# A change to a kernel

A Trainium2 kernel in Tile. Each change is traced through the code before it is run; then its result is given, and at the end why.

## The inputs

From the reference program:

~~~python
D_MODEL = 1024
BATCH = 1
SEQ = 1024
DEPTH = 1
CHUNK = 64
HEAD_DIM = 64
N_HEADS_A = 8
N_HEADS_B = 8
D_A = N_HEADS_A * HEAD_DIM
D_B = N_HEADS_B * HEAD_DIM
D_MIX = D_A + D_B
N_LEFT_CHUNKS = 8
BAND_CHUNKS = N_LEFT_CHUNKS + 1
REL_CLIP = 128
Q_BLOCK = 128
D_FF = 2816
CONV_WIDTH = 3
LN_EPS = 1e-5
DEEPNORM_ALPHA = (2.0 * DEPTH) ** 0.25
DEEPNORM_BETA = (8.0 * DEPTH) ** -0.25
PROJ_COLS = 3 * D_A + N_HEADS_A + 3 * D_B
SPLITS = (D_A, 2 * D_A, 3 * D_A, 3 * D_A + N_HEADS_A,
          3 * D_A + N_HEADS_A + D_B, 3 * D_A + N_HEADS_A + 2 * D_B)
GRID_W = 64
CTX_LEN = 256
N_MIXERS = 3
EPS = 1e-6
D_FF_2 = 4 * D_MODEL
N_DIRS = 2
GLA_HEADS = 4
GLA_DK = D_MODEL // 2
GLA_DV = D_MODEL
GLA_HK = GLA_DK // GLA_HEADS
GLA_HV = GLA_DV // GLA_HEADS
GLA_IN = 2 * GLA_DK + 2 * GLA_DV
GLA_GATE_RANK = 16
GLA_TAU = 16.0
GLA_CHUNK = 64
MLSTM_HEADS = 4
MLSTM_INNER = 2 * D_MODEL
MLSTM_HD = MLSTM_INNER // MLSTM_HEADS
MLSTM_QKV_BLOCK = 4
MLSTM_CONV = 4
MLSTM_CHUNK = 64
def setup_inputs(seed=0):
    out = dict(first_inputs(seed))
    for name, value in second_inputs(seed + 1).items():
        if name != "x":
            out[name + "_2"] = value
    return out
def setup_inputs(seed=0):
    import zlib
    import numpy as np
    out = dict(_drawn_inputs(seed))
    spreads = {}
    factors = {'rel_bias': 5.62,
     'conv_b': 5.966,
     'ctx_2': 3.249,
     'c_ctx_2': 5.108,
     'ada_b_2': 3.26,
     'norm1_g_2': 7.005,
     'norm2_g_2': 19.476,
     'gla_b_a_2': 5.903,
     'gla_g_head_2': 8.0,
     'final_g_2': 7.728}
    for name, (base, spread) in spreads.items():
        noise = np.random.default_rng([zlib.crc32(name.encode()), seed]).standard_normal(out[name].shape)
        drawn = base * np.exp(spread * noise) if base else spread * noise
        out[name] = jnp.asarray(drawn.astype(out[name].dtype))
    for name, factor in factors.items():
        out[name] = (out[name] * factor).astype(out[name].dtype)
    return out
~~~

## The kernel

This version passes the check below. Parts that the changes do not touch are left out, as marked.

~~~python
from collections import deque
from contextlib import ExitStack
import numpy as np
import concourse.bass as bass
import concourse.tile as tile
from concourse import mybir
from concourse.masks import make_identity
F32 = mybir.dt.float32
F32R = mybir.dt.float32r
BF16 = mybir.dt.bfloat16
AF = mybir.ActivationFunctionType
ALU = mybir.AluOpType
PSUM = bass.MemoryType.PSUM
P = 128
D = 1024
T = 1024
NT = T // P
KD = D // P
BIG = 3.0e38
LN_EPS = 1e-5
EPS = 1e-6
ALPHA = 2.0 ** 0.25
DFF = 2816
NCH = DFF // P
NMLP = 4096 // P
LAG = 2
CTXSHARE = 60000
CTXL = 256
HV = 256
QSC = 128.0 ** -0.5
TAU = 16.0
def drain(gen):
    for _ in gen:
        pass
def merge(gens):
    live = [[g, float(total), 0.0] for g, total in gens]
    while live:
        s = min(live, key=lambda e: e[2] / e[1])
        try:
            s[2] += next(s[0]) or 1.0
        except StopIteration:
            live.remove(s)
def build(tc, I, out, dbg=None, stop=None):
    nc = tc.nc
    PE, ACT, DVE, POOL, SP = nc.tensor, nc.scalar, nc.vector, nc.gpsimd, nc.sync
    ctx = ExitStack()
    def pool(stack, name, bufs, **kw):
        return stack.enter_context(tc.tile_pool(name=name, bufs=bufs, **kw))
# ... lines 49 to 52 left out
    banks = {}
    def set_banks(st, n, plan):
        banks.clear()
        for tag, (width, bufs, uses) in plan.items():
            pl = pool(st, f"ps{n}{tag}", bufs, space=PSUM)
            for u in uses.split():
                banks[u] = (pl, tag, 512 * width)
    def acc(use, n=512):
        pl, tag, width = banks[use]
        return pl.tile([P, width], F32, tag=tag, name=use)[:, 0:n]
    ident = const.tile([P, P], F32, name="ident")
    ones = const.tile([P, 1], F32, name="ones")
    mhalf = const.tile([P, 1], F32, name="mhalf")
    POOL.memset(mhalf, -0.5)
    hi = actp.tile([P, KD, T], F32R, name="act_hi")
    lo = actp.tile([P, KD, T], F32R, name="act_lo")
    def split(raw, h, l, scale=None):
        if scale is None:
            ACT.copy(h, raw)
            DVE.tensor_tensor(out=l, in0=raw, in1=h, op=ALU.subtract)
        else:
            ACT.activation(h, raw, AF.Identity, scale=scale)
            DVE.scalar_tensor_tensor(out=l, in0=raw, scalar=scale, in1=h, op0=ALU.mult, op1=ALU.subtract)
    def wlist(name):
        a = I[name]
        n = int(np.prod(a.shape[:-2]))
        if len(a.shape) == 4:
            a = a.rearrange("a b p n -> (a b) p n")
        return [a[i] for i in range(n)]
    def w_get(ap):
        n = ap.shape[-1]
        r = rawp.tile([P, n], F32, tag="raw", name="raw")
        SP.dma_start(out=r, in_=ap)
        h = wp.tile([P, n], F32R, tag="wh", name="wh")
        l = wp.tile([P, n], F32R, tag="wl", name="wl")
        split(r, h, l)
        return h, l
    def mm3(o, ah, al, bh, bl, first, last):
        PE.matmul(out=o, lhsT=ah, rhs=bh, start=first, stop=False)
        PE.matmul(out=o, lhsT=ah, rhs=bl, start=False, stop=False)
        PE.matmul(out=o, lhsT=al, rhs=bh, start=False, stop=last)
    vec = {n: const.tile([P, 8], F32, name=f"v_{n}") for n in ("gs1", "sh1", "gsc", "shc", "gs2", "sh2")}
    ng = const.tile([P, 2, 8], F32, name="ng")
    adab = const.tile([P, 6, 8], F32, name="adab")
    ghead = const.tile([P, 8], F32, name="ghead")
    cs = const.tile([P, 16], F32, name="cs")
    convc = const.tile([P, 2 * NCH, 4], F32, name="convc")
    SP.dma_start(out=convc, in_=I["conv"])
    SP.dma_start(out=ng, in_=I["norms"])
    SP.dma_start(out=adab, in_=I["ada_b_p"])
    SP.dma_start(out=ghead, in_=I["ghead"])
    SP.dma_start(out=cs, in_=I["cs"])
    m2d = tc.dram_tile([P, D], F32, name="m2d")
    m5d = tc.dram_tile([P, D], F32, name="m5d")
    def ada(v, c0, n, ar, ac):
        accs = [ac.tile([P, n], F32, tag="acc", name="ada_acc")]
        if v < 2:
            accs.append(ac.tile([P, n], F32, tag="acc2", name="ada_acc2"))
        for k in range(KD):
            w = ar.tile([P, n], F32, tag="w", name="ada_w")
            SP.dma_start(out=w, in_=I["ada_w"][2 * v + c0 // 512, k][:, c0 % 512:c0 % 512 + n])
            for i, a in enumerate(accs):
                s = cs[:, 8 * i + k:8 * i + k + 1]
                if k == 0:
                    DVE.tensor_scalar(out=a, in0=w, scalar1=s, scalar2=None, op0=ALU.mult)
                else:
                    DVE.scalar_tensor_tensor(out=a, in0=w, scalar=s, in1=a, op0=ALU.mult, op1=ALU.add)
            yield 1
        if v in (2, 5):
            psum = acc("ada", n)
            PE.matmul(out=psum, lhsT=ones.to_broadcast([P, P]), rhs=accs[0], start=True, stop=True)
            o = ac.tile([P, n], F32, tag="acc2", name="ada_o")
            cols = slice(c0, c0 + n)
            SP.dma_start(out=o, in_=I["ada_b"][v:v + 1, cols].to_broadcast([P, n]))
            DVE.tensor_tensor(out=o, in0=o, in1=psum, op=ALU.add)
            SP.dma_start(out=(m2d if v == 2 else m5d)[:, cols], in_=o)
        else:
            hs = slice(c0 // P, (c0 + n) // P)
            for i, a in enumerate(accs):
                psum = acc("ada", n // P)
                for j in range(n // P):
                    PE.matmul(out=psum[:, j:j + 1], lhsT=a[:, j * P:j * P + P], rhs=ones, start=True, stop=True)
                d = vec[{0: ("sh1", "shc"), 1: ("gs1", "gsc"), 3: ("sh2",), 4: ("gs2",)}[v][i]][:, hs]
                DVE.tensor_tensor(out=d, in0=psum, in1=adab[:, v, hs], op=ALU.add)
                if v in (1, 4):
                    DVE.scalar_tensor_tensor(out=d, in0=d, scalar=1.0, in1=ng[:, 0 if v == 1 else 1, hs], op0=ALU.add, op1=ALU.mult)
        yield 1
    ydram = [tc.dram_tile([P, T], F32, name=f"ydram{p}") for p in range(6)]
    def attention_phase():
        st = ExitStack()
        set_banks(st, "a", {"S": (1, 3, "S"), "tp": (1, 2, "ptp ada"), "mm": (1, 2, "proj"), "y": (1, 1, "y")})
        vp = pool(st, "vp", 1)
        qkp = pool(st, "qk", 2)
        pp = pool(st, "pp", 4)
        ptp = pool(st, "pt", 4)
        bp = pool(st, "bp", 2)
        yp = pool(st, "yp", 1)
        sm = pool(st, "sm", 4)
        f1 = pool(st, "f1", 1)
        ar = pool(st, "ar0", 2)
        Wqk, Wv = wlist("wqk"), wlist("wv")
        Wv0 = wlist("wv0")
        pair = {}
        V = [None] * NT
        def q_out(p, half, psum):
            X0, X1 = pair[p][:2]
            c = slice(half * 512, half * 512 + 512)
            a, b = slice(0, 64), slice(64, 128)
            ACT.activation(X0[a, c], psum[a], AF.Copy, scale=-0.125)
            ACT.activation(X1[b, c], psum[b], AF.Copy, scale=-0.125)
            DVE.scalar_tensor_tensor(out=X0[b, c], in0=psum[a], scalar=-0.125, in1=X0[a, c], op0=ALU.mult, op1=ALU.subtract)
            DVE.scalar_tensor_tensor(out=X1[a, c], in0=psum[b], scalar=-0.125, in1=X1[b, c], op0=ALU.mult, op1=ALU.subtract)
        def k_out(p, half, psum):
            Y0, Y1, Dk = pair[p][2:]
            c = slice(half * 512, half * 512 + 512)
            a, b = slice(0, 64), slice(64, 128)
            ACT.copy(Dk[:, c], psum)
            DVE.tensor_copy(out=Y0[b, c], in_=Dk[a, c])
            DVE.tensor_copy(out=Y1[a, c], in_=Dk[b, c])
            DVE.tensor_tensor(out=Y0[a, c], in0=psum[a], in1=Dk[a, c], op=ALU.subtract)
            DVE.tensor_tensor(out=Y1[b, c], in0=psum[b], in1=Dk[b, c], op=ALU.subtract)
        def alloc_pair(p):
            pair[p] = [qkp.tile([P, T], F32R, tag=n, name=n) for n in ("X0", "X1", "Y0", "Y1", "Dk")]
        def qk_proj(p):
            alloc_pair(p)
            for n, which in enumerate((q_out, k_out)):
                wh, wl = w_get(Wqk[2 * p + n])
                for half in range(2):
                    c = slice(half * 512, half * 512 + 512)
                    psum = acc("proj")
                    for k in range(KD):
                        kc = slice(k * P, k * P + P)
                        mm3(psum, wh[:, kc], wl[:, kc], hi[:, k, c], lo[:, k, c], k == 0, k == KD - 1)
                        if k % 2 == 1:
                            yield 1300
                    which(p, half, psum)
        zt = f1.tile([P, NT * 8], F32, name="zt")
        def v_proj(g):
            w2 = [w_get(Wv0[i] if g == 0 else Wv[2 * g - 2 + i]) for i in range(2)]
            n = 264 if g == 0 else 256
            for t in range(NT):
                tc_ = slice(t * P, t * P + P)
                psum = acc("proj", n)
                for k in range(KD):
                    wh, wl = w2[k // 4]
                    kc = slice((k % 4) * n, (k % 4) * n + n)
                    PE.matmul(out=psum, lhsT=hi[:, k, tc_], rhs=wh[:, kc], start=(k == 0), stop=False)
                    PE.matmul(out=psum, lhsT=hi[:, k, tc_], rhs=wl[:, kc], start=False, stop=False)
                    PE.matmul(out=psum, lhsT=lo[:, k, tc_], rhs=wh[:, kc], start=False, stop=(k == KD - 1))
                v = vp.tile([P, 4, 2, 64], F32R, tag=f"v{t}", name=f"v{t}")
                V[t] = v
                pv = psum[:, 0:256].rearrange("p (h d) -> p h d", h=4)
                ACT.copy(v[:, :, 0, :], pv)
                DVE.tensor_tensor(out=v[:, :, 1, :], in0=pv, in1=v[:, :, 0, :], op=ALU.subtract)
                if g == 0:
                    ACT.copy(zt[:, t * 8:t * 8 + 8], psum[:, 256:264])
                yield 2600
        alloc_pair(0)
        (qh, ql), (kh, kl) = w_get(Wqk[0]), w_get(Wqk[1])
        pq, pk = [acc("proj") for _ in range(2)], [acc("ptp") for _ in range(2)]
        for k in range(KD):
            r = pp.tile([P, T], F32, tag="P", name="xraw")
# ... lines 215 to 221 left out
        identb = f1.tile([P, P], BF16, name="identb")
        maskb = f1.tile([P, P], BF16, name="maskb")
        make_identity(nc, ident)
        DVE.tensor_copy(out=identb, in_=ident)
        POOL.memset(maskb, 0.0)
        POOL.affine_select(out=maskb, in_=maskb, pattern=[[-1, P]], compare_op=ALU.is_ge, fill=BIG, base=0, channel_multiplier=1)
        POOL.memset(ones, 1.0)
        sel8 = f1.tile([64, 8], F32R, name="sel8")
        selt = f1.tile([64, 8], F32, name="selt")
        DVE.tensor_copy(out=selt, in_=ident[0:64, 0:8])
        DVE.tensor_copy(out=selt[32:64], in_=ident[32:64, 32:40])
        DVE.tensor_copy(out=sel8, in_=selt)
        bf = f1.tile([8, 1], F32, name="bf")
        SP.dma_start(out=bf, in_=I["b_forget"])
# ... lines 236 to 238 left out
        cums = f1.tile([64, T], F32R, name="cums")
        def forget_sums():
            fa = pp.tile([P, T], F32, tag="P", name="fa")[0:8]
            fb = pp.tile([P, T], F32, tag="P", name="fb")[0:8]
            POOL.memset(cums.bitcast(F32), 0.0)
            for half in range(2):
                c = slice(half * 512, half * 512 + 512)
# ... lines 246 to 250 left out
                ACT.activation(fa[:, c], z8, AF.Abs, bias=bf)
                DVE.tensor_scalar(out=fb[:, c], in0=z8, scalar1=bf, scalar2=0.0, op0=ALU.add, op1=ALU.min)
            ACT.activation(fa, fa, AF.Exp, scale=-1.0)
            ACT.activation(fa, fa, AF.Ln, bias=1.0)
            DVE.tensor_tensor(out=fb, in0=fb, in1=fa, op=ALU.subtract)
            DVE.tensor_tensor_scan(out=fa, data0=ones[0:8].to_broadcast([8, T]), data1=fb, initial=0.0, op0=ALU.mult, op1=ALU.add)
            ACT.copy(cums[0:8], fa)
            DVE.tensor_tensor(out=cums[32:40], in0=fa, in1=cums[0:8], op=ALU.subtract)
        bias = {}
        def make_bias(h):
            bt = bp.tile([P, T], F32, tag="bias", name="bias")
            if h >= 8:
                for half in range(2):
                    c = slice(half * 512, half * 512 + 512)
                    psum = acc("S")
                    PE.matmul(out=psum, lhsT=sel8[:, h - 8:h - 7].to_broadcast([64, P]), rhs=cums[:, c], start=True, stop=True)
                    ACT.copy(bt[:, c], psum)
            else:
                SP.dma_start(out=bt[:, 0:640], in_=I["relb"][h])
                POOL.tensor_scalar(out=bt[:, 0:640], in0=bt[:, 0:640], scalar1=-1.0, scalar2=None, op0=ALU.mult)
                POOL.memset(bt[0:64, 576:640], BIG)
                POOL.memset(bt[64:128, 0:64], BIG)
            bias[h] = bt
        ytile = {}
        Pt = {}
        yacc = {}
        def keys(h, t):
            return 0 if h >= 8 else max(0, t - 4)
        def stage_qk(h, j, i):
            t = 2 * j + i
            X0, X1, Y0, Y1, Dk = pair[h // 2]
            X, Y = (X0, Y0) if h % 2 == 0 else (X1, Y1)
            rows = slice(0, 64) if h % 2 == 0 else slice(64, 128)
            k0 = keys(h, t)
            W = (t + 1 - k0) * P
            tq = slice(t * P, t * P + P)
            Pm = pp.tile([P, T], F32, tag="P", name="P")
            mx = sm.tile([P, 4], F32, tag="mx", name="mx")
            b0 = 0 if h >= 8 else 640 - W
            cuts = [0, W] if W <= 512 else [0, P * ((W // P + 1) // 2), W]
            for n, (c0, c1) in enumerate(zip(cuts, cuts[1:])):
                S = acc("S", c1 - c0)
                kc = slice(k0 * P + c0, k0 * P + c1)
                PE.matmul(out=S, lhsT=X[:, tq], rhs=Y[:, kc], start=True, stop=False)
                diag = h >= 8 and c1 == W
                PE.matmul(out=S, lhsT=X[rows, tq], rhs=Dk[rows, kc], start=False, stop=not diag)
                if diag:
                    PE.matmul(out=S[:, c1 - c0 - P:c1 - c0], lhsT=identb, rhs=maskb, start=False, stop=True)
                DVE.tensor_tensor_reduce(out=Pm[:, c0:c1], in0=S, in1=bias[h][:, b0 + c0:b0 + c1], scale=1.0,
                                         scalar=BIG if n == 0 else mx[:, 3:4], op0=ALU.add, op1=ALU.min,
                                         accum_out=mx[:, 0:1] if c1 == W else mx[:, 3:4])
            ACT.activation(Pm[:, 0:W], Pm[:, 0:W], AF.Exp, bias=mx[:, 0:1], scale=-1.0, accum_out=mx[:, 1:2])
            DVE.reciprocal(out=mx[:, 2:3], in_=mx[:, 1:2])
            POOL.tensor_scalar(out=Pm[:, 0:W], in0=Pm[:, 0:W], scalar1=mx[:, 2:3], scalar2=0.0, op0=ALU.mult, op1=ALU.add)
            Pt[h, t] = Pm
        def items(h, j):
            t0, t1 = 2 * j, 2 * j + 1
            a0, a1 = keys(h, t0), keys(h, t1)
            full = [kb for kb in range(min(a0, a1), t1 + 1) if a0 <= kb <= t0 and a1 <= kb <= t1]
            part = [(kb, 0) for kb in range(a0, t0 + 1) if kb not in full]
            part += [(kb, 1) for kb in range(a1, t1 + 1) if kb not in full]
            grans, cur, used = [], [], 0
            for kb, qs in [(kb, (0, 1)) for kb in full] + [(kb, (i,)) for kb, i in part]:
                n = P * len(qs)
                if used + n > 512:
                    grans.append((cur, used))
                    cur, used = [], 0
                cur.append((kb, qs, used))
                used += n
            grans.append((cur, used))
            return grans
        def stage_t(h, j, gran):
            cur, used = gran
            tp = acc("ptp")
            for kb, qs, off in cur:
                for n, i in enumerate(qs):
                    t = 2 * j + i
                    kk = (kb - keys(h, t)) * P
                    PE.transpose(out=tp[:, off + n * P:off + n * P + P], in_=Pt[h, t][:, kk:kk + P], identity=ident)
            ph = ptp.tile([P, 512], F32R, tag="ph", name="ph")
            pl = ptp.tile([P, 512], F32R, tag="pl", name="pl")
            ACT.copy(ph[:, 0:used], tp[:, 0:used])
            DVE.tensor_tensor(out=pl[:, 0:used], in0=tp[:, 0:used], in1=ph[:, 0:used], op=ALU.subtract)
            return ph, pl
        def stage_pv(h, j, gran, pt, first, last):
            if first:
                yacc[h, j] = acc("y", 256)
            yps = yacc[h, j]
            cur, used = gran
            for n, (kb, qs, off) in enumerate(cur):
                lhsT = V[kb][:, h % 4].rearrange("p a d -> p (a d)")
                w = P * len(qs)
                o = yps[:, qs[0] * P:qs[0] * P + w]
                for m, part in enumerate(pt):
                    PE.matmul(out=o, lhsT=lhsT, rhs=part[:, off:off + w], start=(first and n == 0 and m == 0),
                              stop=(last and n == len(cur) - 1 and m == 1))
        def stage_y(h, j):
            yps = yacc.pop((h, j))
            p = h // 2
            if p not in ytile:
                ytile[p] = yp.tile([P, T], F32, tag="y", name="y")
            tmp = sm.tile([64, 256], F32, tag="ytmp", name="ytmp", bufs=2)
            ACT.copy(tmp, yps[64:128])
            r = (h % 2) * 64
            DVE.tensor_tensor(out=ytile[p][r:r + 64, j * 256:j * 256 + 256], in0=yps[0:64], in1=tmp, op=ALU.add)
            if h % 2 == 1 and j == 3 and p < 6:
                SP.dma_start(out=ydram[p], in_=ytile[p])
        vdone = [0]
        feed = [iter(())]
        def need_v(n):
            while vdone[0] < n:
                next(feed[0])
        pend = deque()
        def pv_next():
            cur, g, pt, first, last = pend.popleft()
            need_v(8 * (cur[0] // 4) + 2 * cur[1] + 2)
            stage_pv(*cur, g, pt, first, last)
            if last:
                stage_y(*cur)
        def attn(pairs):
            units = [(h, j) for p in pairs for h in (2 * p, 2 * p + 1) for j in range(4)]
            for n in range(len(units) + 1):
                nxt = units[n] if n < len(units) else None
                cur = units[n - 1] if n else None
                grans = items(*cur) if cur else []
                if nxt:
                    if nxt[1] == 0:
                        make_bias(nxt[0])
                    stage_qk(nxt[0], nxt[1], 0)
                    yield 150 * (2 * nxt[1] + 1)
                for gi, g in enumerate(grans):
                    pt = stage_t(*cur, g)
                    pend.append((cur, g, pt, gi == 0, gi == len(grans) - 1))
                    if gi == 0 and nxt:
                        stage_qk(nxt[0], nxt[1], 1)
                    yield 450
                    if len(pend) > LAG:
                        pv_next()
                    yield 450
                if not cur and nxt:
                    stage_qk(nxt[0], nxt[1], 1)
            while pend:
                pv_next()
                yield 450
        def attn_cost(p):
            return sum(900 * len(items(h, j)) + 150 * (2 * j + 1) for h in (2 * p, 2 * p + 1) for j in range(4)) + 450 * LAG
        def projections(p):
            if p % 2 == 0:
                for c in v_proj(p // 2):
                    vdone[0] += 1
                    yield c
                if p == 0:
                    forget_sums()
            if p < 7:
                yield from qk_proj(p + 1)
        def modulation():
            ACT.activation(cs, cs, AF.Silu)
            for v in range(2):
                for c in range(0, D, 256):
                    yield from ada(v, c, 256, ar, f1)
        mod = modulation()
        def some(gen, n):
            for _ in range(n):
                try:
                    yield next(gen)
                except StopIteration:
                    return
        def split_y(p):
            if p < 6:
                y = pp.tile([P, T], F32, tag="P", name="yl")
                SP.dma_start(out=y, in_=ydram[p])
            else:
                y = ytile[p]
            kk = (p + 4) % 8
            split(y, hi[:, kk, :], lo[:, kk, :])
        for p in range(8):
            feed[0] = projections(p)
            merge([(some(mod, 13), 13), (attn([p]), attn_cost(p)), (feed[0], 20800 * ((p % 2 == 0) + (p < 7)) + 1)])
            if p == 6 and stop != "attn":
                split_y(6)
        if stop != "attn":
            for p in (0, 1, 2, 3, 4, 5, 7):
                split_y(p)
        return st, ytile
    st, ytile = attention_phase()
    if stop == "attn":
        for p in range(6):
            r = rawp.tile([P, T], F32, tag="raw", name="raw")
            SP.dma_start(out=r, in_=ydram[p])
            SP.dma_start(out=dbg["y"][(p + 4) % 8], in_=r)
        for p in (6, 7):
            SP.dma_start(out=dbg["y"][(p + 4) % 8], in_=ytile[p])
        st.close()
        ctx.close()
# ... lines 445 to 447 left out
    res = [resp.tile([P, D], F32, name=f"res{t}") for t in range(NT)]
# ... lines 449 to 452 left out
    def toks(t):
        return slice(t * P, t * P + P)
    def rstd_of(v, eps, scale=1.0):
        t = small.tile([P, 2], F32, tag="rstd", name="rstd")
        DVE.tensor_scalar(out=t[:, 0:1], in0=v, scalar1=scale, scalar2=eps, op0=ALU.mult, op1=ALU.add)
        POOL.tensor_tensor(out=t[:, 1:2], in0=t[:, 0:1], in1=mhalf, op=ALU.pow)
        return t[:, 1:2]
    def sums():
        return small.tile([P, 6], F32, tag="mv", name="mv")
    def layer_norm(r, mv, g, b, junk):
        DVE.tensor_scalar(out=mv[:, 2:3], in0=mv[:, 0:1], scalar1=mv[:, 1:2], scalar2=-1.0 / D, op0=ALU.add, op1=ALU.mult)
        ACT.activation(junk, r, AF.Square, bias=mv[:, 2:3], accum_out=mv[:, 3:4])
        rs = rstd_of(mv[:, 3:4], LN_EPS, 1.0 / D)
        POOL.tensor_scalar(out=r, in0=r, scalar1=mv[:, 2:3], scalar2=rs, op0=ALU.add, op1=ALU.mult)
        DVE.tensor_tensor(out=r, in0=r, in1=g, op=ALU.mult)
        DVE.tensor_tensor(out=r, in0=r, in1=b, op=ALU.add)
    def add_sum(o, a, b, s):
        DVE.tensor_tensor_reduce(out=o, in0=a, in1=b, scale=1.0, scalar=0.0, op0=ALU.add, op1=ALU.add, accum_out=s)
    def rms_of(r, junk, eps=EPS, n=D):
        ss = small.tile([P, 1], F32, tag="ss", name="ss")
        ACT.activation(junk, r, AF.Square, accum_out=ss)
        return rstd_of(ss, eps, 1.0 / n)
    def transposed(src, t, hi_t=None, lo_t=None, full=None, scale=None, shift=None, use="xtp"):
        hi_t = hi if hi_t is None else hi_t
        lo_t = lo if lo_t is None else lo_t
        for b in range(2):
            tp = acc(use)
            for j in range(4):
                k = 4 * b + j
                PE.transpose(out=tp[:, j * P:j * P + P], in_=src[:, k * P:k * P + P], identity=ident)
            o = tp.rearrange("p (k t) -> p k t", k=4)
            if full is not None:
                for j in range(4):
                    k = 4 * b + j
                    ACT.activation(full[:, k, :], tp[:, j * P:j * P + P], AF.Identity, bias=shift[:, k:k + 1], scale=scale[:, k:k + 1])
                o = full[:, 4 * b:4 * b + 4, :]
            h = hi_t[:, 4 * b:4 * b + 4, toks(t)]
            if full is None:
                ACT.copy(h, o)
            else:
                POOL.tensor_scalar(out=h, in0=o, scalar1=1.0, scalar2=0.0, op0=ALU.mult, op1=ALU.add)
            DVE.tensor_tensor(out=lo_t[:, 4 * b:4 * b + 4, toks(t)], in0=o, in1=h, op=ALU.subtract)
    def bcast(dst, name, row=0):
        a = I[name]
        SP.dma_start(out=dst, in_=a[row:row + 1, :].to_broadcast([P, D]))
    def square_product(wname, done, scale=None, st=None):
        wo = pool(st, "wo", 8)
        W = I[wname]
        for half in range(2):
            ws = []
            for k in range(KD):
                r = rawp.tile([P, 512], F32, tag="raw", name="raw")
                SP.dma_start(out=r, in_=W[k, half])
                h = wo.tile([P, 512], F32R, tag="h", name="woh")
                l = wo.tile([P, 512], F32R, tag="l", name="wol")
                split(r, h, l, None if scale is None else scale[:, k:k + 1])
                ws.append((h, l))
            for t in range(NT):
# ... lines 511 to 513 left out
                done(t, half, psum)
                yield 5200
    gc = gt = ge = gv = gs = gS = None
    a2s = ba = None
    Wg, Wgv, Wgr = wlist("g_qk"), wlist("g_v"), wlist("g_r")
    Wgv0 = wlist("g_v0")
    def gate_weights():
        nonlocal a2s, ba
        a2s = gc.tile([96, 2, 512], F32R, name="a2s")
        ba = gc.tile([P, 8], F32, name="ba")
        SP.dma_start(out=ba, in_=I["b_a"])
        r2 = rawp.tile([96, 2, 512], F32, tag="raw", name="a2raw")
        for i in range(3):
            SP.dma_start(out=r2[32 * i:32 * i + 32], in_=I["a2"])
        ACT.copy(a2s, r2)
        DVE.tensor_tensor(out=a2s[32:64], in0=r2[32:64], in1=a2s[32:64], op=ALU.subtract)
    def low_rank(hs, ht, c0, n):
        c = slice(c0, c0 + n)
        psum = acc("hps", n)[0:32]
        for t in range(n // P):
            PE.transpose(out=psum[:, toks(t)], in_=ht[c0 // P + t], identity=ident)
        ACT.copy(hs[0:32, c], psum)
        ACT.copy(hs[32:64, c], psum)
        DVE.tensor_tensor(out=hs[64:96, c], in0=psum, in1=hs[0:32, c], op=ALU.subtract)
    def gates(hs, h, c0, n, e, with_q):
# ... lines 539 to 541 left out
        for d in range(2):
# ... lines 543 to 545 left out
            t1 = gt.tile([P, n], F32, tag="t1", name="t1")
            t2 = gt.tile([P, n], F32, tag="t2", name="t2")
            ACT.activation(t1, z, AF.Abs, bias=b)
            ACT.activation(t1, t1, AF.Exp, scale=-1.0)
            DVE.tensor_scalar(out=t2, in0=z, scalar1=b, scalar2=0.0, op0=ALU.add, op1=ALU.min)
            t12.append((t1, t2))
        for t1, t2 in t12:
            ACT.activation(t1, t1, AF.Ln, bias=1.0)
        for d, (t1, t2) in enumerate(t12):
            DVE.tensor_tensor(out=t2, in0=t2, in1=t1, op=ALU.subtract)
            for t in range(m):
                DVE.tensor_tensor_scan(out=t1[:, toks(t)], data0=ones.to_broadcast([P, P]), data1=t2[:, toks(t)], initial=0.0, op0=ALU.mult, op1=ALU.add)
            t3 = t1.rearrange("p (t s) -> p t s", s=P)
            DVE.tensor_copy(out=e[d][:, 2, ts], in_=t3[:, :, 63])
# ... lines 560 to 564 left out
            if with_q:
                q = ge.tile([P, n], F32, tag="q", name="eq")
                ACT.activation(q, t1, AF.Exp, scale=1.0 / TAU)
                eq.append(q)
            k = ge.tile([P, n], F32, tag="k", name="ek")
# ... lines 570 to 572 left out
    def tile_factors(e, nt):
        for d in range(2):
            if d == 0:
                DVE.tensor_tensor(out=e[d][:, 2, 0:nt - 1], in0=e[d][:, 0, 1:nt], in1=e[d][:, 1, 0:nt - 1], op=ALU.mult)
            else:
                DVE.tensor_tensor(out=e[d][:, 2, 1:nt], in0=e[d][:, 0, 1:nt], in1=e[d][:, 1, 0:nt - 1], op=ALU.mult)
    def decays():
        return [gs.tile([P, 4, NT], F32, tag=f"e{d}", name="e") for d in range(2)]
    def feature_product(w, ah, al, N):
        wh, wl = w_get(w)
        for c0 in range(0, N, 512):
            c = slice(c0, min(N, c0 + 512))
            psum = acc("fp", c.stop - c0)
            for k in range(KD):
                kc = slice(k * P, k * P + P)
                mm3(psum, wh[:, kc], wl[:, kc], ah[:, k, c], al[:, k, c], k == 0, k == KD - 1)
            yield c0 // 512, psum
    def token_product(w2, ah, al, nt, n=HV):
        w2 = [w_get(w) for w in w2]
        for t in range(nt):
            psum = acc("tokp", n)
            for k in range(KD):
                wh, wl = w2[k // 4]
                kc = slice((k % 4) * n, (k % 4) * n + n)
                PE.matmul(out=psum, lhsT=ah[:, k, toks(t)], rhs=wh[:, kc], start=(k == 0), stop=False)
                PE.matmul(out=psum, lhsT=ah[:, k, toks(t)], rhs=wl[:, kc], start=False, stop=False)
                PE.matmul(out=psum, lhsT=al[:, k, toks(t)], rhs=wh[:, kc], start=False, stop=(k == KD - 1))
            yield t, psum
    def k_tokens(kt):
        tp = acc("ktp", P)
        PE.transpose(out=tp, in_=kt, identity=ident)
        k = gs.tile([P, P], F32, tag="ktok", name="ktok")
        ACT.copy(k, tp)
        return k
    def state_sum(kt, v):
        k = k_tokens(kt)
        psum = acc("dS", HV)
        PE.matmul(out=psum, lhsT=k, rhs=v, start=True, stop=True)
        return psum
    def order(d, nt):
        return list(range(nt)) if d == 0 else list(range(nt - 1, -1, -1))
    def context(st):
# ... lines 615 to 618 left out
        ch = gc.tile([P, KD, CTXL], F32R, name="ctx_h")
        cl = gc.tile([P, KD, CTXL], F32R, name="ctx_l")
        hs = gc.tile([96, CTXL], F32R, name="ctx_hs")
        for t in range(2):
# ... lines 623 to 626 left out
            transposed(x, t, ch, cl, f.rearrange("p (k t) -> p k t", k=KD), vec["gsc"], vec["shc"], use="ctp")
            yield 900
        ht = [gc.tile([P, 32], F32, name=f"ctx_ht{t}") for t in range(2)]
        for h in range(4):
            v = []
            def values():
                for t, psum in token_product(Wgv[2 * h:2 * h + 2] if h else Wgv0, ch, cl, 2, HV if h else HV + 32):
                    v.append(gv.tile([P, HV], F32, tag="v", name="vctx"))
                    ACT.copy(v[t], psum[:, 0:HV])
                    if h == 0:
                        ACT.copy(ht[t], psum[:, HV:HV + 32])
                    yield 2600
            if h == 0:
                yield from values()
                low_rank(hs, ht, 0, CTXL)
            e = decays()
            _, ek = gates(hs, h, 0, CTXL, e, False)
            tile_factors(e, 2)
            yield 300
            for _, psum in feature_product(Wg[2 * h + 1], ch, cl, CTXL):
                for d in range(2):
                    DVE.tensor_tensor(out=ek[d], in0=psum, in1=ek[d], op=ALU.mult)
                yield 2600
            if h:
                yield from values()
            for d in range(2):
                a, b = order(d, 2)
                s = gS.tile([P, HV], F32, tag="S", name="S0")
# ... lines 655 to 658 left out
                p1 = state_sum(ek[d][:, toks(b)], v[b])
                DVE.tensor_tensor(out=s, in0=p1, in1=s, op=ALU.add)
                DVE.tensor_scalar(out=s, in0=s, scalar1=fin, scalar2=None, op0=ALU.mult)
                SP.dma_start(out=s0d[2 * h + d], in_=s)
                yield 1100
    def mixed():
        st = ExitStack()
        set_banks(st, "m", {"sq": (1, 3, "sq"), "tp": (1, 2, "xtp"), "c": (1, 2, "z hps fp tokp"), "ct": (1, 1, "ctp ktp dS")})
        aux = pool(st, "aux", 1)
        aux2 = pool(st, "aux2", 2)
        g, b = aux.tile([P, D], F32, name="ln1g"), aux.tile([P, D], F32, name="ln1b")
        bcast(g, "ln1_g")
        bcast(b, "ln1_b")
        junk = aux.tile([P, D], BF16, name="junk")
        mv = {}
        def done(t, half, psum):
            c = slice(half * 512, half * 512 + 512)
            x = aux2.tile([P, 512], F32, tag="x", name="xres")
            SP.dma_start(out=x, in_=I["x"][toks(t), c])
            POOL.tensor_scalar(out=x, in0=x, scalar1=ALPHA, scalar2=0.0, op0=ALU.mult, op1=ALU.add)
            if half == 0:
                mv[t] = aux.tile([P, 6], F32, name=f"mv{t}")
            add_sum(res[t][:, c], psum, x, mv[t][:, half:half + 1])
            if half == 1:
                layer_norm(res[t], mv[t], g, b, junk)
                transposed(res[t], t)
        merge([(square_product("w_out", done, st=st), 83200), (context(st), CTXSHARE)])
        st.close()
    mixed()
    def dump_res(key):
        for t in range(NT):
            SP.dma_start(out=dbg[key][toks(t), :], in_=res[t])
        ctx.close()
    if stop == "x1":
        return dump_res("x1")
    def up(w, name):
        wh, wl = w_get(w)
        psum = acc("up", T)
        for half in range(2):
            c = slice(half * 512, half * 512 + 512)
            for k in range(KD):
                kc = slice(k * P, k * P + P)
                mm3(psum[:, c], wh[:, kc], wl[:, kc], hi[:, k, c], lo[:, k, c], k == 0, k == KD - 1)
        return psum
    def down(chs, g, wds, wdr, wdp, evac, tile_outer):
        def load(ch, half):
            r = wdr.tile([P, 512], F32, tag="r", name="wdraw")
            SP.dma_start(out=r, in_=wds[2 * ch + half])
            h = wdp.tile([P, 512], F32R, tag="h", name="wdh")
            l = wdp.tile([P, 512], F32R, tag="l", name="wdl")
            split(r, h, l)
            return h, l
        def one(t, half, ws):
            psum = acc("down")
            for n, ch in enumerate(chs):
                gh, gl = g[ch]
                mm3(psum, gh[:, toks(t)], gl[:, toks(t)], *ws[n], n == 0, n == len(chs) - 1)
            evac(t, half, psum)
        if tile_outer:
            ws = [[load(ch, half) for ch in chs] for half in range(2)]
            for t in range(NT):
                for half in range(2):
                    one(t, half, ws[half])
                yield t
        else:
            for half in range(2):
                ws = [load(ch, half) for ch in chs]
                for t in range(NT):
                    one(t, half, ws)
                yield half
    def ffn():
        st = ExitStack()
        set_banks(st, "f", {"mm": (1, 2, "down"), "tp": (1, 2, "xtp ada"), "big": (2, 2, "up tokp")})
        wdp = pool(st, "wdp", 6)
        ar = pool(st, "ar", 2)
        ac = pool(st, "ac", 1)
        gp = pool(st, "gp", 4)
        wdr = pool(st, "wdr", 2)
        cp = pool(st, "cp", 2)
        Wu, Wd = wlist("w_up"), wlist("w_down")
        groups = [list(range(i, min(i + 3, NCH))) for i in range(1, NCH, 3)]
        groups = [[0]] + groups
        def conv(psum, i, tag):
            o = cp.tile([P, T], F32, tag=tag, name="conv")
            c = convc[:, i, :]
            ACT.activation(o, psum, AF.Identity, scale=c[:, 2:3], bias=c[:, 3:4])
            DVE.scalar_tensor_tensor(out=o[:, 1:T], in0=psum[:, 0:T - 1], scalar=c[:, 1:2], in1=o[:, 1:T], op0=ALU.mult, op1=ALU.add)
            DVE.scalar_tensor_tensor(out=o[:, 2:T], in0=psum[:, 0:T - 2], scalar=c[:, 0:1], in1=o[:, 2:T], op0=ALU.mult, op1=ALU.add)
            return o
        def evac(n):
            def f(t, half, psum):
                r = res[t][:, half * 512:half * 512 + 512]
                if n == 0:
                    DVE.scalar_tensor_tensor(out=r, in0=r, scalar=ALPHA, in1=psum, op0=ALU.mult, op1=ALU.add)
                elif n < len(groups) - 1:
                    DVE.tensor_tensor(out=r, in0=r, in1=psum, op=ALU.add)
                else:
                    if half == 0:
                        mv[t] = sums()
                    add_sum(r, psum, r, mv[t][:, half:half + 1])
                    if half == 1:
                        norm2(t)
# ... lines 761 to 764 left out
        def norm2(t):
            if not gb:
                gb.extend(gp.tile([P, D], F32, tag=c, name=f"ln2{c}") for c in ("gh", "gl"))
                bcast(gb[0], "ln2_g")
                bcast(gb[1], "ln2_b")
                junk.append(wdr.tile([P, D], BF16, tag="r", name="junk"))
            layer_norm(res[t], mv[t], *gb, junk[0])
            if stop != "x2":
                SP.dma_start(out=x2d[t], in_=res[t])
        def norm1(t):
            xn = cp.tile([P, D], F32, tag="cg", name="xn")
            rs = rms_of(res[t], junk[0])
            POOL.tensor_scalar(out=xn, in0=res[t], scalar1=rs, scalar2=0.0, op0=ALU.mult, op1=ALU.add)
            full = cp.tile([P, KD, P], F32, tag="cv", name="full")
            transposed(xn, t, full=full, scale=vec["gs1"], shift=vec["sh1"])
        def first_values():
            for t, psum in token_product(Wgv0, hi, lo, NT, HV + 32):
                ACT.copy(v0[t], psum[:, 0:HV])
                ACT.copy(ht[t], psum[:, HV:HV + 32])
                yield
        def modulation():
            for v in range(2, 6):
                for c in range(0, D, 256):
                    yield from ada(v, c, 256, ar, ac)
        mod = modulation()
        def gated(ch):
            for _ in range(7):
                next(mod, None)
            cv = conv(up(Wu[2 * ch], "uv"), 2 * ch, "cv")
            cg = conv(up(Wu[2 * ch + 1], "ug"), 2 * ch + 1, "cg")
            ACT.activation(cg, cg, AF.Gelu_apprx_tanh)
            DVE.tensor_tensor(out=cv, in0=cv, in1=cg, op=ALU.mult)
            return cv
        def halved(cv):
            o = gp.tile([P, T], F32R, tag="gh", name="gh"), gp.tile([P, T], F32R, tag="gl", name="gl")
            split(cv, *o)
            return o
        prev = iter(())
        for n, chs in enumerate(groups):
            last = n == len(groups) - 1
            g = {ch: halved(gated(ch)) for ch in (chs[:1] if last else chs)}
            if last:
                wait = {ch: gated(ch) for ch in chs[1:]}
                drain(prev)
                g.update({ch: halved(cv) for ch, cv in wait.items()})
            prev = down(chs, g, Wd, wdr, wdp, evac(n), last)
            if not last:
# ... lines 812 to 835 left out
    mask2 = gc.tile([P, 2, P], F32, name="mask2")
    POOL.memset(mask2, 1.0)
    POOL.affine_select(out=mask2[:, 0, :], in_=mask2[:, 0, :], pattern=[[1, P]], compare_op=ALU.is_ge, fill=0.0, base=0, channel_multiplier=-1)
    POOL.affine_select(out=mask2[:, 1, :], in_=mask2[:, 1, :], pattern=[[-1, P]], compare_op=ALU.is_ge, fill=0.0, base=0, channel_multiplier=1)
    hs = gc.tile([96, T], F32R, name="hs")
    head = {}
    def prepare(h):
        G = [([], [], e) for e in decays()]
# ... lines 844 to 850 left out
        for i, psum in feature_product(Wg[2 * h], hi, lo, T):
# ... lines 852 to 854 left out
        for i, psum in feature_product(Wg[2 * h + 1], hi, lo, T):
# ... lines 856 to 859 left out
        for t, psum in token_product(Wgv[2 * h:2 * h + 2], hi, lo, NT) if h else ():
            v.append(gv.tile([P, HV], F32, tag="v", name="v"))
            ACT.copy(v[t], psum)
        head[h] = G, v
    def tile_of(parts, t):
        return parts[t // 4][:, toks(t % 4)]
    def scan(h):
        G, v = head.pop(h)
        S0 = []
        for d in range(2):
            s = gS.tile([P, HV], F32, tag="Sf" if d == 0 else "S", name="Sin", bufs=2 if d == 0 else None)
# ... lines 871 to 875 left out
        def step(d, t, s, tag):
            f = G[d][2][:, 2, t:t + 1]
            n = gS.tile([P, HV], F32, tag=tag, name="Snew", bufs=2 if d == 0 else None)
            ACT.activation(n, s, AF.Identity, scale=f)
            psum = state_sum(tile_of(G[d][1], t), v[t])
            DVE.scalar_tensor_tensor(out=n, in0=psum, scalar=f, in1=n, op0=ALU.mult, op1=ALU.add)
            return n
# ... lines 883 to 886 left out
        for t in range(NT):
# ... lines 888 to 890 left out
            am = gs.tile([P, 2, P], F32, tag="am", name="am")
            DVE.tensor_tensor(out=am, in0=att.rearrange("p (d t) -> p d t", d=2), in1=mask2, op=ALU.mult)
            asum = gs.tile([P, P], F32, tag="asum", name="asum")
# ... lines 894 to 900 left out
            ss = small.tile([P, 1], F32, tag="ss", name="oss")
# ... lines 902 to 905 left out
    def gate_out(h):
        for t, psum in token_product(Wgr[2 * h:2 * h + 2], hi, lo, NT):
            s = gs.tile([P, HV], F32, tag="sil", name="sil")
            ACT.activation(s, psum, AF.Silu)
            dst = res[t][:, h * HV:h * HV + HV]
            DVE.tensor_tensor(out=dst, in0=dst, in1=s, op=ALU.mult)
# ... lines 912 to 919 left out
    def o_projection():
        st = ExitStack()
# ... lines 922 to 926 left out
        m = aux.tile([P, D], F32, name="m2b")
        SP.dma_start(out=m, in_=m2d)
        def done(t, half, psum):
            c = slice(half * 512, half * 512 + 512)
            r = res[t]
            x = aux2.tile([P, 512], F32, tag="x", name="x2res")
# ... lines 933 to 935 left out
            if half == 1:
                SP.dma_start(out=hd[t], in_=r)
                xn = aux2.tile([P, D], F32, tag="xn", name="xn2")
                full = aux2.tile([P, KD, P], F32, tag="full", name="full2")
# ... lines 940 to 947 left out
    def mlp():
        st = ExitStack()
# ... lines 950 to 957 left out
        m5 = fc.tile([P, D], F32, name="m5b")
        SP.dma_start(out=m5, in_=m5d)
        fg = fc.tile([P, D], F32, name="fg")
        bcast(fg, "final_g")
        def evac(n):
            def f(t, half, psum):
# ... lines 964 to 969 left out
                if n == len(groups) - 1 and half == 1:
                    r = res[t]
                    h = rp.tile([P, D], F32, tag="r", name="hres")
# ... lines 973 to 979 left out
        for n, chs in enumerate(groups):
            g = {}
            for ch in chs:
                r = rp.tile([P, T], F32, tag="r", name="relu")
                ACT.activation(r, up(W1[ch], "u"), AF.Relu)
                ACT.activation(r, r, AF.Square)
                g[ch] = gp.tile([P, T], F32R, tag="gh", name="gh"), gp.tile([P, T], F32R, tag="gl", name="gl")
# ... lines 987 to 991 left out
def tiles_of(w, cols):
    a = w[:, cols]
    n = a.shape[1]
    return np.ascontiguousarray(a.reshape(KD, P, n).transpose(1, 0, 2).reshape(P, KD * n))
def halves(w, cols):
    a = w[:, cols]
    n = a.shape[1]
    return np.ascontiguousarray(a.reshape(2, 4, P, n).transpose(0, 2, 1, 3).reshape(2, P, 4 * n))
def by_part(v):
    return np.ascontiguousarray(v.reshape(8, P).T)
def cut(w):
    return np.ascontiguousarray(w.reshape(-1, P, 2, 512).transpose(0, 2, 1, 3))
# ... lines 1004 to 1052 left out
def kernel(**inputs):
# ... lines 1054 to 1058 left out
    for name, a in layout(inputs).items():
        a = np.ascontiguousarray(a)
        arrays[f"in_{name}"] = a
        aps[name] = nc.dram_tensor(f"in_{name}", a.shape, mybir.dt.from_np(a.dtype), kind="ExternalInput").ap()
    out = nc.dram_tensor("out_0", (T, D), F32, kind="ExternalOutput").ap()
# ... lines 1064 to 1068 left out
~~~

## The check

Each version is built for the chip and then run in the instruction-level simulator with its race detector on. The run must end, and the outputs must be finite and agree with the reference within bounds. A version can fail by a data race, a semaphore race, a deadlock, NaN or inf, wrong values, a read of memory that it has not written, or a refusal by the build. The simulator fills memory that was never written with NaN and refuses most reads of bytes that still belong to an earlier tile. Tile gives a tile its slot at its first write; tiles of one tag take their slots in the order in which the code first writes them, while other ready work may be reordered; a deadlock over slots is found when the kernel is built.

## Change 1, to the kernel above

~~~diff
--- before.py
+++ after.py
@@ -23,7 +23,8 @@
 DFF = 2816
 NCH = DFF // P
 NMLP = 4096 // P
-LAG = 2
+LAG = 1
+AHEAD = 3
 CTXSHARE = 60000
 CTXL = 256
 HV = 256
@@ -114,7 +115,11 @@
             for i, a in enumerate(accs):
                 s = cs[:, 8 * i + k:8 * i + k + 1]
                 if k == 0:
-                    DVE.tensor_scalar(out=a, in0=w, scalar1=s, scalar2=None, op0=ALU.mult)
+                    (POOL if v < 2 else DVE).tensor_scalar(out=a, in0=w, scalar1=s, scalar2=0.0, op0=ALU.mult, op1=ALU.add)
+                elif v < 2:
+                    x = ac.tile([P, n], F32, tag="prod", name="ada_prod", bufs=2)
+                    POOL.tensor_scalar(out=x, in0=w, scalar1=s, scalar2=0.0, op0=ALU.mult, op1=ALU.add)
+                    POOL.tensor_tensor(out=a, in0=a, in1=x, op=ALU.add)
                 else:
                     DVE.scalar_tensor_tensor(out=a, in0=w, scalar=s, in1=a, op0=ALU.mult, op1=ALU.add)
             yield 1
@@ -140,11 +145,11 @@
     ydram = [tc.dram_tile([P, T], F32, name=f"ydram{p}") for p in range(6)]
     def attention_phase():
         st = ExitStack()
-        set_banks(st, "a", {"S": (1, 3, "S"), "tp": (1, 2, "ptp ada"), "mm": (1, 2, "proj"), "y": (1, 1, "y")})
+        set_banks(st, "a", {"S": (1, 2, "S"), "tp": (1, 3, "ptp ada"), "mm": (1, 2, "proj"), "y": (1, 1, "y")})
         vp = pool(st, "vp", 1)
         qkp = pool(st, "qk", 2)
-        pp = pool(st, "pp", 4)
-        ptp = pool(st, "pt", 4)
+        pp = pool(st, "pp", 5)
+        ptp = pool(st, "pt", 3)
         bp = pool(st, "bp", 2)
         yp = pool(st, "yp", 1)
         sm = pool(st, "sm", 4)
@@ -167,8 +172,8 @@
             c = slice(half * 512, half * 512 + 512)
             a, b = slice(0, 64), slice(64, 128)
             ACT.copy(Dk[:, c], psum)
-            DVE.tensor_copy(out=Y0[b, c], in_=Dk[a, c])
-            DVE.tensor_copy(out=Y1[a, c], in_=Dk[b, c])
+            ACT.copy(Y0[b, c], psum[a])
+            ACT.copy(Y1[a, c], psum[b])
             DVE.tensor_tensor(out=Y0[a, c], in0=psum[a], in1=Dk[a, c], op=ALU.subtract)
             DVE.tensor_tensor(out=Y1[b, c], in0=psum[b], in1=Dk[b, c], op=ALU.subtract)
         def alloc_pair(p):
@@ -285,7 +290,7 @@
             W = (t + 1 - k0) * P
             tq = slice(t * P, t * P + P)
             Pm = pp.tile([P, T], F32, tag="P", name="P")
-            mx = sm.tile([P, 4], F32, tag="mx", name="mx")
+            mx = sm.tile([P, 4], F32, tag="mx", name="mx", bufs=8)
             b0 = 0 if h >= 8 else 640 - W
             cuts = [0, W] if W <= 512 else [0, P * ((W // P + 1) // 2), W]
             for n, (c0, c1) in enumerate(zip(cuts, cuts[1:])):
@@ -361,41 +366,54 @@
             while vdone[0] < n:
                 next(feed[0])
         pend = deque()
+        pvdone = [0]
         def pv_next():
             cur, g, pt, first, last = pend.popleft()
             need_v(8 * (cur[0] // 4) + 2 * cur[1] + 2)
             stage_pv(*cur, g, pt, first, last)
             if last:
                 stage_y(*cur)
-        def attn(pairs):
-            units = [(h, j) for p in pairs for h in (2 * p, 2 * p + 1) for j in range(4)]
-            for n in range(len(units) + 1):
-                nxt = units[n] if n < len(units) else None
-                cur = units[n - 1] if n else None
-                grans = items(*cur) if cur else []
-                if nxt:
-                    if nxt[1] == 0:
-                        make_bias(nxt[0])
-                    stage_qk(nxt[0], nxt[1], 0)
-                    yield 150 * (2 * nxt[1] + 1)
+                pvdone[0] += 1
+        units = [(h, j) for h in range(16) for j in range(4)]
+        issued = [0]
+        def ahead(n):
+            while issued[0] < min(n, 2 * len(units)):
+                (h, j), i = units[issued[0] // 2], issued[0] % 2
+                if i == 0 and j == 0:
+                    if h % 2 == 0 and h:
+                        yield -1
+                    make_bias(h)
+                stage_qk(h, j, i)
+                issued[0] += 1
+                yield 75 * (2 * j + 1)
+        def attn():
+            for n, cur in enumerate(units):
+                yield from ahead(2 * n + AHEAD + 1)
+                grans = items(*cur)
                 for gi, g in enumerate(grans):
                     pt = stage_t(*cur, g)
                     pend.append((cur, g, pt, gi == 0, gi == len(grans) - 1))
-                    if gi == 0 and nxt:
-                        stage_qk(nxt[0], nxt[1], 1)
+                    if gi == 0:
+                        yield from ahead(2 * n + AHEAD + 2)
                     yield 450
                     if len(pend) > LAG:
                         pv_next()
                     yield 450
-                if not cur and nxt:
-                    stage_qk(nxt[0], nxt[1], 1)
             while pend:
                 pv_next()
                 yield 450
         def attn_cost(p):
             return sum(900 * len(items(h, j)) + 150 * (2 * j + 1) for h in (2 * p, 2 * p + 1) for j in range(4)) + 450 * LAG
+        stream = attn()
+        def until_pair():
+            for c in stream:
+                if c < 0:
+                    return
+                yield c
         def projections(p):
             if p % 2 == 0:
+                while pvdone[0] < 8 * p:
+                    yield 300
                 for c in v_proj(p // 2):
                     vdone[0] += 1
                     yield c
@@ -425,7 +443,7 @@
             split(y, hi[:, kk, :], lo[:, kk, :])
         for p in range(8):
             feed[0] = projections(p)
-            merge([(some(mod, 13), 13), (attn([p]), attn_cost(p)), (feed[0], 20800 * ((p % 2 == 0) + (p < 7)) + 1)])
+            merge([(some(mod, 13), 13), (until_pair(), attn_cost(p)), (feed[0], 20801 * ((p % 2 == 0) + (p < 7)) + 1)])
             if p == 6 and stop != "attn":
                 split_y(6)
         if stop != "attn":
~~~

### Trace

**Step 1. The diff, hunk by hunk.**
- Constants: `LAG` 2 to 1, new `AHEAD = 3`.
- `ada`: for `v < 2` the products and sums go to POOL, with a new tile tag `prod` (2 bufs, 1 KiB each) in the pool passed as `ac` (`f1`).
- Banks: `S` 3 to 2, `tp` 2 to 3; the total stays 2+3+2+1 = 8. `pp` 4 to 5, `ptp` 4 to 3.
- `k_out`: Y0[b] and Y1[a] come by `ACT.copy` from `psum`, not by DVE from `Dk`.
- `mx` gets `bufs=8`.
- `attn` becomes one stream over all 64 units, with `ahead`, `issued`, `pvdone`, a `-1` marker, and `until_pair`.
- `projections` waits on `pvdone[0] < 8 * p`.
- The merge takes `until_pair()`, and the feed total is 20801 per part.

**Step 2. `ada` on POOL.** Are the operands legal? `w`, `cs`, `x` and `a` are all SBUF, so the skill's rule that GpSimd cannot touch PSUM is kept. `a` is written at k = 0 before `in0=a` at k = 1. `x` is written by the line above its read. In `ffn` only v from 2 to 5 occurs, so `prod` never appears there. The final `psum` matmul reads `a` as before. This closes.

**Step 3. `k_out`.** `ACT.copy(Y0[b, c], psum[a])` moves partitions 0..63 to 64..127 as the DVE copy did. ScalarE may read PSUM, and `stage_y` already does `ACT.copy(tmp, yps[64:128])`. The value is the same float32 rounded to F32R, by the engine that also makes `Dk`. Y0[a] and Y1[b] still get the residuals. All of Y0 and Y1 is written.

**Step 4. Space.** `pp` gains 4 KiB, `ptp` loses 2 × 2 KiB, `prod` adds 2 KiB, and `mx` adds a few dozen bytes each for four more slots. `rawp` and `wp` are created in left-out lines 49 to 52, so the total cannot be formed. Growth is about 2 KiB.

**Step 5. P slots.** At unit n, `ahead(2n + 4)` issues tiles up to index 2n+3. After the first granule `ahead(2n + 5)` adds index 2n+4. Live tiles are then 2n..2n+4, five in five slots. Index 2n+5 comes only with unit n+1, after all transposes of unit n have been issued. For n = 0: four, then a fifth; unit 1 begins by issuing index 5, into a slot freed by unit 0.

Could `fa` and `fb` of `forget_sums` block? They queue behind the live tiles, and the remaining `stage_t` calls of the current unit read P tiles already written and do not need `fa`. Which PSUM use the left-out lines 246 to 250 name is unseen; no printed line shows a cycle.

**Step 6. S, mx and bias slots.** A `stage_qk` with W > 512 takes two S tiles, each read by the DVE reduction right after; two banks serve this. `mx` lives until POOL's normalisation, and eight slots cover it. `make_bias(h)` takes the slot of h-2, whose `stage_qk` calls all come earlier. `pair[p]` is used for the last time before the `-1` marker, and `alloc_pair(p+2)` comes a merge later.

**Step 7. V overwrites.** `v_proj(g)` replaces `V[t]` while the tail of the previous pair may still need the old one. At p = 2 the feed yields 300 until `pvdone[0]` is 16. Units leave `pend` in order, so the first unit of pair 2 reaches `need_v` only after unit 15 has raised `pvdone` to 16; then `next(feed[0])` makes progress. The tail units ask for at most 8 × (h//4) + 8 V tiles, already counted. No endless loop, and no old V lost. The guard line closes it.

**Step 8. What is complete when a merge returns?** The old `attn([p])` ended with `while pend: pv_next()`, so every `stage_y` of pair p came before the merge returned. Now `until_pair` returns at `-1`. For p = 6 the units are 48 to 55, and the marker comes before index 112 (unit 56, h = 14).
- n = 53: `ahead(110)`, then `ahead(111)`.
- n = 54 (h = 13, j = 2): `ahead(112)` issues indices up to 111 with no marker. Then `stage_t` of granule 0, then `ahead(113)`: issued is 112, h = 14 is even and j = 0, i = 0, so `yield -1`.

The stream is suspended there. Unit 54 has only its first granule in `pend`, and unit 55 (h = 13, j = 3) has not begun its transposes.

Does anything else push the stream on before the merge returns? The other two generators are `some(mod, 13)` and the feed; neither calls `next` on `stream`. `need_v` only pulls the feed. So `stage_y(13, 2)` and `stage_y(13, 3)` have not been traced.

**Step 9. Who reads that result?** Directly after the merge the unchanged lines are `if p == 6 and stop != "attn": split_y(6)`. With p = 6, `split_y` takes the branch `y = ytile[p]` and does `split(y, hi[:, kk, :], lo[:, kk, :])` with kk = 2, over all [128, 1024].

`stage_y` writes `ytile[p][r:r + 64, j * 256:j * 256 + 256]` with r = 64 for h = 13. Columns 512:1024 of rows 64..127 have no write before this read in code order. A dependency can only order the read after writes already traced; the two later `stage_y` calls become writes after the read. No schedule fills those columns first.

What lies there? `yp` has one buffer of tag `y`, so `ytile[6]` sits in the slot of `ytile[5]`. Those bytes are still the earlier tile's, which the check refuses to read. Had they not been, wrong values would go into `hi` and `lo`, chunk 2.

**Step 10. Are the other pairs hit?** For p < 6 the `ydram` store is issued inside `stage_y` at h odd, j = 3, so a late tail is harmless: the reload comes after the last merge. For p = 7 no marker follows, so `stream` runs to its end and `split_y(7)` is complete. `ytile[7]` is created after the resumed tail of pair 6. Only p = 6 is hit.

**Step 11. Weighing.** The early `split_y(6)` reads a quarter of `ytile[6]` before its writers exist, on every schedule and with the printed lines alone. Build-time trouble is weaker: the space total is unseen but grows little, and no slot cycle was found. The stale values would also be wrong, but the refused read is met first. The forecast is a failure by a read of bytes never written for this tile and still held from `ytile[5]`.

Verdict before the run: it reads memory that it has not written, or goes out of bounds (chance of passing: 3 in 100).

### Result

The version read memory that it had not written, or went out of bounds.

~~~text
RuntimeError: Attempt to read data for sbuf tensor y_5375 (id: 859) accessed memory that's potentially conflicting with
  - y_4729 (line 356, 
~~~

## Trying a fix

Steps 8 and 9 found this fault: `y_5375` is likely `ytile[6]` and `y_4729` the earlier `ytile[5]` in the one slot of `yp`; the message is cut after line 356. The split has to follow `stage_y(13, 3)` in the code, and `stage_y` is a place for it.

~~~diff
--- before.py
+++ after.py
@@ -361,4 +361,6 @@
             if h % 2 == 1 and j == 3 and p < 6:
                 SP.dma_start(out=ydram[p], in_=ytile[p])
+            elif (p, h % 2, j) == (6, 1, 3) and stop != "attn":
+                split_y(6)
         vdone = [0]
         feed = [iter(())]
@@ -445,6 +447,4 @@
             feed[0] = projections(p)
             merge([(some(mod, 13), 13), (until_pair(), attn_cost(p)), (feed[0], 20801 * ((p % 2 == 0) + (p < 7)) + 1)])
-            if p == 6 and stop != "attn":
-                split_y(6)
         if stop != "attn":
             for p in (0, 1, 2, 3, 4, 5, 7):
~~~

All eight writes of `ytile[6]` now precede its split, and `stage_y(14, 0)` follows it. The call falls in the merge of p = 7, after the feed of p = 6 has run out, so no projection still needs the old `hi` and `lo` chunk 2. No tile or slot is added. The one stream stays as it is. The remaining risk is a second fault in the left-out lines or later phases that the refused read hid; that seems small. Chance of passing: 90 in 100.

The patched version passed the check.

The run confirms that the read of `ytile[6]` was the only fault that this check met; the patched version was not run on a chip. The patch cures it: the split follows the last write in the code and keeps the one stream, giving up no part of the change. `pv_next` could carry the same call once `pvdone[0]` is 56. The hunks for POOL, banks and `k_out` passed only together, so none is proven alone.

## Why change 1 failed

The task's check refuses most reads of bytes still held by an earlier tile, this one among them, and in this kernel a dependency reaches only writes that the code has already traced. In the passing kernel `while pend: pv_next()` ended each `attn([p])`, so every `stage_y` of the pair came before `split_y(6)`. On a chip the early split would have filled `hi` and `lo` chunk 2 partly from stale data (not run).

The trace in hindsight. The forecast was right. Steps 8 and 9 decided it: the marker at target 113 with 112 issued, then the read of `ytile[6]` over one pool slot. Step 8 is one unit short: `pv_next` runs only after `ahead`, so when the marker comes `pend` holds the last granule of unit 53 and the first of unit 54, and `stage_y(13, 1)` is untraced too. The unwritten columns in step 9 are therefore 256:1024, and the quarter in step 11 is three of eight blocks of 64 rows by 256 columns, three eighths of the tile; the verdict does not change. Step 4 rested on left-out pools and step 5 on left-out lines of `forget_sums`; the patched version keeps those hunks and passes, which settles space and slot cycles for this check. The guard on `pvdone` in step 7 likewise held.

To carry over. When a generator that used to drain its queue before returning is made one stream that suspends at a marker, trace which calls are still pending there, and check each statement that now comes before them in the code and reads their results or writes over what they still read.
